# A change to a kernel

A Trainium2 kernel in raw Bass. Each change is traced through the code before it is run; then its result is given, and at the end why.

## The inputs

From the reference program:

~~~python
D_MODEL = 1024
BATCH = 1
SEQ = 2048
DEPTH = 1
HEAD_DIM = 64
FOX_HEADS = 8
FOX_WIDTH = FOX_HEADS * HEAD_DIM
DIFF_HEADS = 4
DIFF_V_DIM = 2 * HEAD_DIM
DIFF_WIDTH = DIFF_HEADS * DIFF_V_DIM
DIFF_QK_WIDTH = DIFF_HEADS * 2 * HEAD_DIM
MIX_WIDTH = FOX_WIDTH + DIFF_WIDTH
D_FF = 4 * D_MODEL
Q_BLOCK = 128
RMS_EPS = 1e-6
FORGET_BIAS_INIT = 3.0
LAMBDA_INIT_STD = 0.1
IN_SPLITS = (FOX_WIDTH, FOX_WIDTH, FOX_WIDTH, FOX_HEADS, DIFF_QK_WIDTH, DIFF_QK_WIDTH, DIFF_WIDTH)
IN_COLS = sum(IN_SPLITS)
kernel_name = "hybrid_fox_diffattn_block"
_drawn_inputs = setup_inputs
def setup_inputs(seed: int = 0) -> dict:
    key = jax.random.key(seed)
    ks = jax.random.split(key, 16)
    f32 = jnp.float32
    def gain(k, n):
        return 1.0 + 0.02 * jax.random.normal(k, (DEPTH, n), f32)
    return {
        "x": jax.random.normal(ks[0], (BATCH, SEQ, D_MODEL), f32),
        "g_pre_mix": gain(ks[1], D_MODEL),
        "w_in": jax.random.normal(ks[2], (DEPTH, D_MODEL, IN_COLS), f32) * D_MODEL ** -0.5,
        "b_forget": FORGET_BIAS_INIT + 0.1 * jax.random.normal(ks[3], (DEPTH, FOX_HEADS), f32),
        "lambda_q1": LAMBDA_INIT_STD * jax.random.normal(ks[4], (DEPTH, HEAD_DIM), f32),
        "lambda_k1": LAMBDA_INIT_STD * jax.random.normal(ks[5], (DEPTH, HEAD_DIM), f32),
        "lambda_q2": LAMBDA_INIT_STD * jax.random.normal(ks[6], (DEPTH, HEAD_DIM), f32),
        "lambda_k2": LAMBDA_INIT_STD * jax.random.normal(ks[7], (DEPTH, HEAD_DIM), f32),
        "g_subln": gain(ks[8], DIFF_V_DIM),
        "w_out": jax.random.normal(ks[9], (DEPTH, MIX_WIDTH, D_MODEL), f32) * MIX_WIDTH ** -0.5,
        "g_post_mix": gain(ks[10], D_MODEL),
        "g_pre_mlp": gain(ks[11], D_MODEL),
        "w_up": jax.random.normal(ks[12], (DEPTH, D_MODEL, D_FF), f32) * D_MODEL ** -0.5,
        "w_down": jax.random.normal(ks[13], (DEPTH, D_FF, D_MODEL), f32) * D_FF ** -0.5,
        "g_post_mlp": gain(ks[14], D_MODEL),
    }
def setup_inputs(seed=0):
    import zlib
    import numpy as np
    out = dict(_drawn_inputs(seed))
    spreads = {}
    factors = {'b_forget': 23.312,
     'g_subln': 3.849,
     'g_post_mix': 10.567,
     'g_pre_mlp': 37.481,
     'g_post_mlp': 60.904}
    for name, (base, spread) in spreads.items():
        noise = np.random.default_rng([zlib.crc32(name.encode()), seed]).standard_normal(out[name].shape)
        drawn = base * np.exp(spread * noise) if base else spread * noise
        out[name] = __import__('jax').numpy.asarray(drawn.astype(out[name].dtype))
    for name, factor in factors.items():
        out[name] = (out[name] * factor).astype(out[name].dtype)
    return out
~~~

## The kernel

This version passes the check below. Parts that the changes do not touch are left out, as marked.

~~~python
from collections import defaultdict, namedtuple
from contextlib import ExitStack
import concourse.bass as bass
from concourse import mybir
F32 = mybir.dt.float32
F32R = mybir.dt.float32r
ALU = mybir.AluOpType
ACT = mybir.ActivationFunctionType
AX = mybir.AxisListType
P = 128
D = 1024
S = 2048
KT = D // P
# ... lines 14 to 21 left out
FOX, DIFF = 0, 1
# ... lines 23 to 29 left out
    def sb(self, name, shape, dt=F32):
        return self.ctx.enter_context(self.nc.sbuf_tensor(f"{self.stage}_{name}", shape, dt))
    def ps(self, name, shape):
        return self.ctx.enter_context(self.nc.psum_tensor(f"{self.stage}_{name}", shape, F32))
    def sem(self, name):
        return self.ctx.enter_context(self.nc.semaphore(f"{self.stage}_{name}"))
# ... lines 36 to 48 left out
    for m, (what, n, rb) in enumerate(names):
# ... lines 50 to 55 left out
    last = {}
    for m, job in enumerate(jobs):
        last[job.what, job.n] = m
# ... lines 59 to 78 left out
def project(nc, x, g_pre_mix, w_in, b_forget, qk, vals, q_rows, k_rows):
# ... lines 80 to 83 left out
    OR = 4
# ... lines 85 to 91 left out
    before = {}
    on_bank = {}
    for m, job in enumerate(jobs):
        before[m] = on_bank.get(job.bank)
# ... lines 96 to 104 left out
        for n, part in enumerate(parts):
# ... lines 106 to 109 left out
    with ExitStack() as ctx:
        r = Room(nc, ctx, "pj")
        ident = r.sb("ident", [P, P])
# ... lines 113 to 170 left out
        def pair(t):
# ... lines 172 to 185 left out
        def split_to(z):
# ... lines 187 to 189 left out
            cols = slice(n * P, (n + 1) * P)
            return v_hi[:, :, cols], v_lo[:, :, cols]
        @block.sync
        def _(sp):
# ... lines 194 to 204 left out
            sp.dma_start(gain[:, :], g_pre_mix[0:1, :].to_broadcast([P, D])).then_inc(gain_loaded, 16)
# ... lines 206 to 227 left out
        def _(pool):
            def scale_row(t):
# ... lines 230 to 232 left out
                pool.tensor_tensor(rstd[:, t:t + 1], ms[:, t:t + 1], power[:, :], ALU.pow).then_inc(rstd_step, 1)
            def split_lo(z):
                hi, lo = split_to(z)
                pool.wait_ge(w_hi_ready, z + 1)
                pool.tensor_tensor(lo, raw[:, z % 2], f32(hi), ALU.subtract).then_inc(w_ready, 1)
            def segments(rows, h0, h1, k):
                return rows[k, h0:h1, :].rearrange("h (s j) -> (h s) j", j=SEG)
            pool.memset(ident[:, :], 0.0).then_inc(const_ready, 1)
# ... lines 241 to 278 left out
            for rows, k, src in ((q_rows, 1, zeros), (q_rows, 2, ones), (q_rows, 3, zeros),
                                 (k_rows, 0, negs), (k_rows, 1, zeros), (k_rows, 3, zeros)):
                pool.dma_start(segments(rows, H, H + D4, k), src[0:D4 * SEGS, :]).then_inc(rows_stored, 16)
            for rows, k, src in ((q_rows, 2, negs), (q_rows, 3, negs), (k_rows, 0, ones), (k_rows, 1, ones)):
                pool.dma_start(segments(rows, 0, H, k), src[:, :]).then_inc(rows_stored, 16)
            for piece in range(2, len(pieces)):
                if pieces[piece][0] == "val0" and pieces[piece][1] == 0:
                    for k, src, step in ((0, c_hi, GATES - 1), (1, c_lo, GATES)):
                        pool.wait_ge(gate_step, step)
                        pool.dma_start(segments(q_rows, 0, H, k), f32(src[:, :])).then_inc(rows_stored, 16)
                        pool.dma_start(segments(k_rows, 0, H, k + 2), f32(src[:, :])).then_inc(rows_stored, 16)
                split_lo(piece)
        @block.scalar
        def _(act):
# ... lines 293 to 299 left out
            def split_hi(z):
# ... lines 301 to 306 left out
                elif what == "val1":
                    act.wait_ge(multiplied, last_job["val", FOX] + 1)
                hi, _ = split_to(z)
                act.activation(hi, raw[:, z % 2], ACT.Copy).then_inc(w_hi_ready, 1)
            def store(job):
                act.wait_ge(evacuated, jobs.index(job) + 1)
                src = f32(out_sb[:, job.out % OR, :])
                if job.what == "logit":
                    act.dma_start(logits[:, :, job.rb * 512:(job.rb + 1) * 512].rearrange("z h n -> (z h) n"),
                                  src[0:2 * H, 0:512]).then_inc(stored[job.out % OR], 16)
                elif job.what == "qk":
                    act.dma_start(qk[job.n, :, :, job.rb * 512:(job.rb + 1) * 512].rearrange("z p n -> p z n"),
                                  src.rearrange("p (z n) -> p z n", z=2)).then_inc(stored[job.out % OR], 16)
                else:
                    act.dma_start(vals[job.n, :, job.rb * P:(job.rb + 1) * P, :].rearrange("i p c -> p i c"),
                                  src.rearrange("p (i c) -> p i c", c=256)).then_inc(stored[job.out % OR], 16)
# ... lines 323 to 327 left out
            for what, m, lo, hi in sequence:
                if what == "flip":
                    act.wait_ge(flipped, m + 1)
                    act.activation(h_hi[:, :, bass.ts(m, P)], pair(m), ACT.Copy).then_inc(h_hi_ready, 1)
# ... lines 332 to 359 left out
        def _(dve):
            def normalise(t):
# ... lines 362 to 364 left out
                dve.scalar_tensor_tensor(out=xn[:, t % 2, :], in0=xin[:, t % XR, :], scalar=rstd[:, t:t + 1],
                                         in1=gain[:, :], op0=ALU.mult, op1=ALU.mult).then_inc(xn_ready, 1)
# ... lines 367 to 427 left out
        def _(pe):
            pe.wait_ge(const_ready, 4)
            for what, m, lo, hi in sequence:
# ... lines 431 to 473 left out
                if hi == KT:
                    last.then_inc(multiplied, 1)
PROB_COLUMNS = 141 * 128
PRING = 4
# ... lines 478 to 484 stand in the diff
Turn = namedtuple("Turn", "n b j off end")
def attention_blocks():
    blocks, qb = [], 0
    for u in range(8):
        kind, i = u % 2, u // 2
        order = (0, 1, 2, 3) if kind == FOX else (1, 3, 2, 0)
        for J in order:
# ... lines 492 to 495 left out
def attention_scores(blocks):
    scores = []
    for b in blocks:
        for a in (3, 2, 1, 0):
            keys = (4 * b.J + a + 1) * P
            parts = 2 if keys > 1024 else 1
            for s in ((b.s,) if b.kind == FOX else (0, 1)):
                for part in range(parts):
                    lo = 1024 * part
# ... lines 505 to 515 left out
    places, former, owner, at = {}, {}, [None] * (PROB_COLUMNS // P), 0
# ... lines 517 to 526 left out
class Walk:
    def __init__(self):
        self.steps, self.number, self.lines = [], {}, {}
    def step(self, what, arg, engine, holds, urgency, after=(), result=None, line=None):
        n = len(self.steps)
        self.number[what, arg] = n
        line = (engine, line or what)
        after = [self.number[a] for a in after if a is not None]
        self.steps.append((what, arg, engine, holds, holds if result is None else result, urgency, after,
                           self.lines.get(line)))
        self.lines[line] = n
    def order(self):
        count = len(self.steps)
        missing, followers, heirs = [0] * count, defaultdict(list), {}
        for n, (_, _, _, _, _, _, after, ahead) in enumerate(self.steps):
# ... lines 542 to 555 left out
        while events:
# ... lines 557 to 560 left out
            for engine, waiting in able.items():
# ... lines 562 to 564 left out
                waiting.remove(n)
                what, arg, _, holds, result, _, _, _ = self.steps[n]
                begun.append((what, arg))
                free[engine] = now + holds
                events.setdefault(now + holds, [])
                events.setdefault(now + result + 0.05, []).append(n)
                if n in heirs:
                    lift(heirs[n])
# ... lines 573 to 581 stand in the diff
    walk = Walk()
    by_block, turns_of, parts_of = defaultdict(list), defaultdict(list), defaultdict(list)
    last_score, last_pv, last_q, q_blocks = {}, {}, {}, {}
    for b in blocks:
        q_blocks.setdefault(b.qb, b)
    for sc in scores:
        by_block[sc.b].append(sc)
        parts_of[sc.b, sc.a, sc.s].append(sc)
        last_q[blocks[sc.b].qb] = sc
        for p in pieces_of(sc):
            last_score[blocks[sc.b].u, p] = sc
    for t in turns:
        turns_of[t.b].append(t)
# ... lines 595 to 601 stand in the diff
            loaded.add((what, arg))
            walk.step(what, arg, "SP", holds, urgency, after, holds + 4, line=(what, arg))
    def load_piece(what, u, p, urgency):
        held = u - (2 if p < 2 else 1)
        user, last = ("score", last_score) if what == "load_k" else ("pv", last_pv)
        load(what, (u, p), urgency, [(user, last[held, p])] if held >= 0 else ())
    def variance(b, urgency):
        before = diffs.index(b) - 1
        walk.step("var", b, "PE", 0.25, urgency, [("o_sq", b), ring[-TRING]], 0.45, line="ring")
        walk.step("o_var", b, "DVE", 0.2, urgency,
# ... lines 612 to 626 stand in the diff
        for k, sc in enumerate(ahead):
            at = b.n - 1 + SPREAD * k / len(ahead) - LEAD - (EARLY if not fox and b.J == 3 else 0)
            parts, two, keys = parts_of[b.n, sc.a, sc.s], sc.parts == 2, sc.lo + sc.width
            for p in pieces_of(sc):
                load_piece("load_k", b.u, p, b.n - 2)
            walk.step("score", sc, "PE", 0.00089 * sc.width + 0.03, at + RUSH["score"],
# ... lines 633 to 646 left out
                after.append(("mix", tiles[-3]) if len(tiles) > 2 else None)
            walk.step("exp", sc, "ACT", 0.49 + 0.00083 * sc.width, at + RUSH["exp"], after)
            if sc.part and (fox or sc.s == 0):
                walk.step("fix", (b.n, sc.a), "POOL", 2.0, at + RUSH["fix"], [("corr", sc), ("exp", parts[0])])
            if not fox and sc.s == 1 and sc.part == sc.parts - 1:
                walk.step("chain", (b.n, sc.a), "DVE", 0.9 if two else 0.36, at + RUSH["chain"],
                          [("exp", sc), ("corr", sc) if two else None])
# ... lines 654 to 669 stand in the diff
                after = [("exp", sc) for sc in ahead] + [("fix", (b.n, a)) for a in range(4) if low]
            else:
                after = [("mix", (b.n, a)) for a in range(4)]
            after.append(ring[-TRING] if len(ring) >= TRING else None)
            ring.append(("lo", t))
            load_piece("load_v", b.u, t.j // 4, b.n - 1)
            walk.step("turn", t, "PE", 0.0012 * width, at + RUSH["turn"], after, 0.0012 * width + 0.17, line="ring")
            walk.step("hi", t, "ACT", 0.2 + 0.00083 * width, at + RUSH["hi"],
                      [("turn", t), ("pv", turns[t.n - PRING]) if t.n >= PRING else None])
            walk.step("lo", t, "DVE", 0.16 + 0.00104 * width, at + RUSH["lo"], [("hi", t)], line="ring")
            cost = (0.0009 if fox else 0.00135) * width
# ... lines 681 to 688 stand in the diff
        else:
            d = diffs.index(b)
# ... lines 691 to 700 stand in the diff
    scores = attention_scores(blocks)
    turns = attention_turns(blocks)
# ... lines 703 to 715 stand in the diff
    last_score = {sc.b: sc for sc in scores}
    top_no = {sc.g: n for n, sc in enumerate(sc for sc in scores if sc.part == 1)}
    fix_no = {at: n + 1 for n, at in enumerate((sc.b, sc.a) for sc in scores
                                              if sc.part == 1 and (blocks[sc.b].kind == FOX or sc.s == 0))}
    tile_no, chain_done, mix_done = {}, {}, {}
    chains, mixes = 0, {True: 0, False: 0}
    for sc in scores:
# ... lines 723 to 737 left out
    with ExitStack() as ctx:
# ... lines 739 to 742 left out
        q2 = r.sb("q2", [P, 2, 2, 512], F32R)
        v_sb = r.sb("v_sb", [P, 6, 4, 256], F32R)
        probs = r.sb("probs", [P, PROB_COLUMNS])
        probs1 = r.sb("probs1", [P, 2, S])
# ... lines 747 to 753 stand in the diff
        ident = f32(ident_r[:, :])
        mask_q = r.sb("mask_q", [P, P], F32R)
        mean = r.sb("mean", [P, 1])
        half_power = r.sb("half_power", [P, 4])
        inverse = r.sb("inverse", [P, 4])
        nmax = r.sb("nmax", [P, SETS, 4, 2, 2])
        rsum = r.sb("rsum", [P, SETS, 4, 2, 2])
        top = r.sb("top", [P, SETS, 4, 2])
# ... lines 762 to 768 stand in the diff
        nlam = r.sb("nlam", [P, 1])
        gsub = r.sb("gsub", [P, 1])
        made = o_sq[:, 0:2 * P].rearrange("p (a n) -> p a n", n=P)
        lam_in = o_sq[:, 2 * P:4 * P].rearrange("p (a d) -> p a d", d=HD)
        ps_s = r.ps("ps_s", [P, 2, 1024])
        ps_t = r.ps("ps_t", [P, TRING, 512])
# ... lines 775 to 786 left out
        exped = r.sem("exped")
        fixed = r.sem("fixed")
        chained = r.sem("chained")
        mixed = r.sem("mixed")
# ... lines 791 to 805 stand in the diff
        block = ctx.enter_context(nc.Block())
        def tile(sc):
            at = places[sc.b, sc.a] + sc.lo
            return probs[:, at:at + sc.width]
# ... lines 810 to 816 left out
        def _(sp):
            for what, arg in steps:
                if what == "load_k":
                    u, p = arg
                    kind, i, n = u % 2, u // 2, k_slot(u, p)
                    held = u - (2 if p < 2 else 1)
                    if held >= 0:
                        sp.wait_ge(scored, max(sc.g for sc in scores if blocks[sc.b].u == held
# ... lines 825 to 827 left out
                    cols = slice(512 * p, 512 * p + 512)
                    src = qk[(4 if kind == FOX else 12) + i, :, :, cols].rearrange("z (s r) n -> z r s n", s=2)
                    sp.dma_start(f32(k1[0:64, n]), src[0]).then_inc(k_loaded[n], 16)
                    sp.dma_start(f32(k1[64:P, n]), src[0]).then_inc(k_loaded[n], 16)
                    sp.dma_start(f32(k2[64:P, n]), src[1]).then_inc(k_loaded[n], 16)
                    if kind == FOX:
                        sp.dma_start(f32(k2[0:4, n]), k_rows[:, 2 * i:2 * i + 2, cols]).then_inc(k_loaded[n], 16)
# ... lines 835 to 838 left out
                elif what == "load_q":
                    b, n = arg, arg.qb % 2
                    if b.qb >= 2:
                        sp.wait_ge(scored, max(sc.g for sc in scores if blocks[sc.b].qb == b.qb - 2) + 1)
                    else:
                        sp.wait_ge(const_pool, 1)
                    cols = slice(512 * b.J, 512 * b.J + 512)
                    src = qk[(0 if b.kind == FOX else 8) + b.i, :, :, cols].rearrange("z (s r) n -> z r s n", s=2)
                    sp.dma_start(f32(q1[0:64, n]), src[0]).then_inc(q_loaded[n], 16)
                    sp.dma_start(f32(q1[64:P, n]), src[1]).then_inc(q_loaded[n], 16)
                    sp.dma_start(f32(q2[64:P, n]), src[0]).then_inc(q_loaded[n], 16)
# ... lines 850 to 856 left out
                elif what == "load_v":
                    u, p = arg
                    held = u - (2 if p < 2 else 1)
                    if held >= 0:
                        sp.wait_ge(p_used, max(t.n for t in turns if blocks[t.b].u == held and t.j // 4 == p) + 1)
# ... lines 862 to 891 stand in the diff
                sp.wait_ge(o_stored[s], 16 * ((len(pairs) + ORING - 1 - s) // ORING))
        @block.gpsimd
        def _(pool):
            pool.memset(f32(q2[0:64, :, :, :]), 0.0).then_inc(const_pool, 1)
# ... lines 896 to 898 left out
            pool.memset(half_power[:, :], -0.5).then_inc(const_pool, 1)
            pool.memset(inverse[:, :], -1.0).then_inc(const_pool, 1)
# ... lines 901 to 906 left out
            def row_link(ins):
                steps_done[0] += 1
                ins.then_inc(row_step, 1)
                pool.wait_ge(row_step, steps_done[0])
            for what, arg in steps:
                if what == "fix":
                    n, a = arg
                    low = probs[:, places[n, a]:places[n, a] + 1024]
                    first, second = (sc for sc in scores if (sc.b, sc.a) == arg and side(sc) == 0)
                    pool.wait_ge(corrected, top_no[second.g] + 1)
                    pool.wait_ge(exped, first.g + 1)
                    pool.tensor_tensor(low, low, corr[:, n % SETS, a, 0:1].to_broadcast([P, 1024]), ALU.mult)\
                        .then_inc(fixed, 1)
                elif what == "mix" and arg[1] not in DVE_TILES:
# ... lines 921 to 925 left out
                    if keys > 1024:
# ... lines 927 to 929 left out
                        pool.tensor_tensor(one[:, 0:1024], one[:, 0:1024],
                                           factor[:, par, a, 1:2].to_broadcast([P, 1024]), ALU.mult).then_inc(mixed, 1)
# ... lines 932 to 938 left out
                    else:
                        pool.tensor_tensor(one[:, 0:keys], one[:, 0:keys],
                                           factor[:, par, a, 0:1].to_broadcast([P, keys]), ALU.mult).then_inc(mixed, 1)
                        pool.wait_ge(mixed, base - 1)
                        pool.tensor_tensor(probs[:, at:at + keys], probs[:, at:at + keys], one[:, 0:keys],
                                           ALU.add).then_inc(mixed, 1)
# ... lines 945 to 954 stand in the diff
                                                        corr[:, par, :, 0], ALU.mult))
                            row_link(pool.tensor_tensor(total[:, par, :, 0], total[:, par, :, 0],
                                                        rsum[:, par, :, 0, 1], ALU.add))
# ... lines 958 to 983 stand in the diff
                act.wait_ge(const_pool, 3)
                act.dma_start(lam_in[:, n, :], v[0:1, :].to_broadcast([P, HD])).then_inc(const_loaded, 16)
            act.dma_start(gsub[:, :], g_subln.rearrange("o d -> d o")).then_inc(const_loaded, 16)
# ... lines 987 to 989 left out
            for what, arg in steps:
                if what == "corr":
                    sc, par, s = arg, arg.b % SETS, side(arg)
                    act.wait_ge(topped, top_no[sc.g] + 1)
                    act.activation(corr[:, par, sc.a, s:s + 1], nmax[:, par, sc.a, s, 0:1], ACT.Exp, scale=-1.0,
                                   bias=top[:, par, sc.a, s:s + 1]).then_inc(corrected, 1)
# ... lines 996 to 1002 stand in the diff
                        act.wait_ge(maxed, sc.g + 1)
                        bias = nmax[:, par, sc.a, s, 0:1]
                    else:
# ... lines 1006 to 1010 left out
                    act.activation(out, ps_s[:, sc.g % 2, 0:sc.width], ACT.Exp, bias=bias,
                                   accum_out=rsum[:, par, sc.a, s, sc.part:sc.part + 1]).then_inc(exped, 1)
                elif what == "hi":
                    t, at = arg, ring_at["turn", arg]
                    act.wait_ge(x_ready, at + 1)
# ... lines 1016 to 1019 left out
                elif what == "o_half":
                    f = fox_no[arg.n]
                    act.wait_ge(p_used, last_turn[arg.n].n + 1)
                    if arg.n:
                        act.wait_ge(o_free, arg.n)
                    act.activation(o_half[:, :], ps_o[64:P, :], ACT.Copy).then_inc(o_half_ready, 1)
                elif what == "o_sq":
                    d = diff_no[arg.n]
                    act.wait_ge(p_used, last_turn[arg.n].n + 1)
                    if d:
                        act.wait_ge(x_ready, ring_at["var", diffs[d - 1]] + 1)
                    act.activation(o_sq[:, :], ps_o[:, :], ACT.Square).then_inc(o_squared, 1)
        @block.vector
        def _(dve):
# ... lines 1034 to 1046 left out
            dve.tensor_scalar(gsub[:, :], gsub[:, :], 1.0 - LAM_INIT, None, ALU.mult).then_inc(const_dve, 1)
# ... lines 1048 to 1054 left out
            for what, arg in steps:
# ... lines 1056 to 1064 left out
                elif what == "lo":
                    t, at = arg, ring_at["turn", arg]
                    dve.wait_ge(hi_ready, t.n + 1)
                    dve.tensor_tensor(p_lo[:, t.n % PRING, t.off:512], ps_t[:, at % TRING, t.off:512],
                                      f32(p_hi[:, t.n % PRING, t.off:512]), ALU.subtract).then_inc(x_free, 1)
                elif what == "chain":
# ... lines 1071 to 1073 left out
                    sums = rsum[:, par, a, :, 0]
                    if last.parts == 2:
                        dve.wait_ge(corrected, top_no[last.g] + 1)
                        sums = total[:, par, a, :]
# ... lines 1078 to 1088 left out
                elif what == "mix" and arg[1] in DVE_TILES:
# ... lines 1090 to 1093 left out
                    if keys > 1024:
                        dve.scalar_tensor_tensor(out=probs[:, at + 1024:at + keys], in0=one[:, 1024:keys],
                                                 scalar=factor[:, par, a, 0:1], in1=probs[:, at + 1024:at + keys],
                                                 op0=ALU.mult, op1=ALU.add).then_inc(mixed_dve, 1)
# ... lines 1098 to 1103 left out
                elif what == "o_add":
                    n, q = arg.n, arg.qb
                    if q >= ORING:
                        dve.wait_ge(o_stored[q % ORING], 16 * (q // ORING))
                    if arg.kind == FOX:
                        dve.wait_ge(o_half_ready, fox_no[n] + 1)
                        dve.tensor_tensor(o_sb[64 * arg.s:64 * arg.s + 64, q % ORING, :], ps_o[0:64, :], o_half[:, :],
                                          ALU.add).then_inc(o_free, 1)
                    else:
# ... lines 1113 to 1122 stand in the diff
                                             in1=ps_t[:, at % TRING, 0:4], op0=ALU.mult, op1=ALU.add).then_inc(x_free, 1)
        @block.tensor
        def _(pe):
            pe.wait_ge(const_dve, 2)
            seen = set()
# ... lines 1128 to 1131 left out
            for what, arg in steps:
# ... lines 1133 to 1157 left out
                elif what == "turn":
# ... lines 1159 to 1168 left out
                    if at >= TRING:
                        pe.wait_ge(x_free, at - TRING + 1)
# ... lines 1171 to 1173 left out
                    last.then_inc(x_ready, 1)
                elif what == "pv":
                    t, b = arg, blocks[arg.b]
                    p, ring = t.j // 4, t.n % PRING
# ... lines 1178 to 1180 left out
                    if start and b.n >= 1:
                        pe.wait_ge(o_free, b.n)
                    pe.wait_ge(x_free, ring_at["turn", t] + 1)
# ... lines 1184 to 1194 left out
                elif what == "var":
                    at = ring_at["var", arg]
                    pe.wait_ge(o_squared, diff_no[arg.n] + 1)
                    pe.wait_ge(x_free, at - TRING + 1)
# ... lines 1199 to 1204 stand in the diff
        r = Room(nc, ctx, "mo")
        w_hi = r.sb("w_hi", [P, KT, D], F32R)
        w_lo = r.sb("w_lo", [P, KT, D], F32R)
        m_raw = r.sb("m_raw", [P, 2, KT, P])
# ... lines 1209 to 1217 left out
        ident = r.sb("ident", [P, P])
# ... lines 1219 to 1250 left out
        def _(sp):
# ... lines 1252 to 1254 left out
            sp.dma_start(g_post[:, :], g_post_mix[0:1, :].to_broadcast([P, D])).then_inc(gains_loaded, 16)
            sp.dma_start(g_pre[:, :], g_pre_mlp[0:1, :].to_broadcast([P, D])).then_inc(gains_loaded, 16)
# ... lines 1257 to 1268 left out
        def _(pool):
            pool.memset(ident[:, :], 0.0).then_inc(const_ready, 1)
# ... lines 1271 to 1276 left out
            with pool.Fori(0, RT) as t:
                for n in range(2):
# ... lines 1279 to 1282 left out
                    pool.tensor_tensor(rstd[:, n, bass.ds(t, 1)], ss[:, n, bass.ds(t, 1)], power[:, :],
                                       ALU.pow).then_inc(rstd_step, 1)
# ... lines 1285 to 1328 left out
        def _(dve):
# ... lines 1330 to 1338 left out
            def norms(i, s, t):
                dve.wait_ge(rstd_step, 4 * t + 2)
                dve.wait_ge(x2_stored[s], 16 * (i + 1))
                dve.scalar_tensor_tensor(out=y[:, s, :], in0=acc[:, s, :], scalar=rstd[:, 0, bass.ds(t, 1)],
                                         in1=g_post[:, :], op0=ALU.mult, op1=ALU.mult).then_inc(y_step, 1)
# ... lines 1344 to 1346 left out
            def pre_norm(i, s, t):
                dve.wait_ge(rstd_step, 4 * t + 4)
                dve.scalar_tensor_tensor(out=xn[:, s, :], in0=y[:, s, :], scalar=rstd[:, 1, bass.ds(t, 1)],
                                         in1=g_pre[:, :], op0=ALU.mult, op1=ALU.mult).then_inc(xn_ready, 1)
# ... lines 1351 to 1379 left out
        def _(pe):
            pe.sem_inc(multiplied, 2)
            def multiply_first():
                pe.wait_ge(m_ready, 3)
                for k in range(KT):
                    pe.wait_ge(w_ready, k + 1)
                    for lhs, rhs in ((m_hi, w_hi), (m_hi, w_lo), (m_lo, w_hi)):
                        for b in range(D // 512):
                            cols = slice(b * 512, (b + 1) * 512)
# ... lines 1389 to 1392 left out
            def multiply(i, s, t):
# ... lines 1394 to 1396 left out
                for b in range(D // 512):
                    cols = slice(b * 512, (b + 1) * 512)
# ... lines 1399 to 1404 left out
            def transpose(s, t):
                pe.wait_ge(xn_ready, t + 3)
                pe.wait_ge(h_ready, t + 1)
                for k in range(KT):
                    last = pe.transpose(flip[:, s, k * P:(k + 1) * P], xn[:, s, k * P:(k + 1) * P], ident[:, :])
                last.then_inc(flipped, 1)
# ... lines 1411 to 1420 left out
def mlp(nc, h_hi, h_lo, h2T, w_up, w_down, x2, g_post_mlp, out):
# ... lines 1422 to 1430 left out
    with ExitStack() as ctx:
# ... lines 1432 to 1491 left out
        def row(n):
            return ((1 - n // ST) * ST + n % ST) * P
        def first(c):
# ... lines 1495 to 1500 left out
        def _(sp):
# ... lines 1502 to 1512 left out
            def load_x(n):
                if n >= XS:
                    sp.wait_ge(stored[n % XS], 16 * (n // XS))
                sp.dma_start(xres[:, n % XS, :], x2[row(n):row(n) + P, :]).then_inc(x_loaded[n % XS], 16)
# ... lines 1517 to 1548 left out
        def _(pool):
# ... lines 1550 to 1552 left out
            def lo_up(n):
                for f in range(FT):
                    cols = slice(f * P, (f + 1) * P)
# ... lines 1556 to 1558 left out
            def lo_down(n):
                for half in range(2):
                    cols = slice(half * 512, (half + 1) * 512)
# ... lines 1562 to 1606 left out
        def _(act):
            act.sem_inc(relued, 4)
            def hi_up(n, f, early=False):
                cols = slice(f * P, (f + 1) * P)
# ... lines 1611 to 1616 left out
            def hi_down(n, early):
                act.wait_ge(dn_loaded, 16 * (n + 1))
                for half in range(2):
                    cols = slice(half * 512, (half + 1) * 512)
# ... lines 1621 to 1655 left out
        def _(dve):
# ... lines 1657 to 1679 left out
            def down(w, c, s):
# ... lines 1681 to 1684 left out
                for b, (t, half) in enumerate(by_tile if final(c) else by_half):
                    g = n * YB + b
                    cols = slice(half * 512, (half + 1) * 512)
# ... lines 1688 to 1705 left out
        def _(pe):
            pe.sem_inc(up_done, UB)
            pe.sem_inc(dn_done, 2 * YB)
            def up(w, c, s):
                n = w * NC + c
                for b in range(UB):
# ... lines 1712 to 1714 left out
                    cols = slice(f * P, (f + 1) * P)
# ... lines 1716 to 1728 left out
            def down(w, c, s):
# ... lines 1730 to 1732 left out
                for b, (t, half) in enumerate(by_tile if final(c) else by_half):
                    g = n * YB + b
                    cols = slice(half * 512, (half + 1) * 512)
# ... lines 1736 to 1750 left out
def hybrid_block(nc, x, g_pre_mix, w_in, b_forget, lambda_q1, lambda_k1, lambda_q2, lambda_k2,
                 g_subln, w_out, g_post_mix, g_pre_mlp, w_up, w_down, g_post_mlp, out):
    qk = nc.dram_tensor("qk", [16, 2, P, S], F32).ap()
# ... lines 1754 to 1769 left out
def kernel(**inputs):
# ... lines 1771 to 1776 left out
    for name in _INS:
        a = _np.ascontiguousarray(inputs[name])
        arrays[f"in_{name}_dram"] = a
        args.append(nc.dram_tensor(f"in_{name}_dram", a.shape, _mybir.dt.from_np(a.dtype), kind="ExternalInput").ap())
    args.append(nc.dram_tensor("out_0_dram", (1, S, D), _mybir.dt.float32, kind="ExternalOutput").ap())
# ... lines 1782 to 1784 left out
~~~

## The check

Each version is built for the chip and then run in the instruction-level simulator with its race detector on. The run must end, and the outputs must be finite and agree with the reference within bounds. A version can fail by a data race, a semaphore race, a deadlock, NaN or inf, wrong values, a read of memory that it has not written, or a refusal by the build. The simulator fills memory that was never written with NaN and refuses most reads of bytes that still belong to an earlier tile.

## Change 1, to the kernel above

~~~diff
--- before.py
+++ after.py
@@ -478,7 +478,7 @@
 TRING = 3
 SETS = 6
 ORING = 3
-VAR_LAG = 5
+SPREAD_LAG, VAR_LAG, POW_LAG = 2, 3, 5
 DVE_TILES = (0,)
 Block = namedtuple("Block", "n kind i J s u qb")
 Score = namedtuple("Score", "g b a s part parts lo width last")
@@ -573,9 +573,9 @@
         assert len(begun) == count, (len(begun), count)
         self.ends = now
         return begun
-RUSH = {"score": -1.22, "max": -0.39, "corr": 0.1, "exp": 0.11, "fix": 0.34, "chain": -0.49, "mix": 0.53,
-        "turn": 0.12, "hi": 0.1, "lo": -0.23, "pv": 0.25}
-SPREAD, LEAD, EARLY = 1.06, 0.49, 0.72
+RUSH = {"score": -0.98, "max": -0.24, "corr": 0.23, "exp": 0.27, "fix": -0.06, "chain": -0.22, "mix": 0.63,
+        "turn": 0.04, "hi": 0.14, "lo": -0.12, "pv": 0.25}
+SPREAD, LEAD, EARLY = 1.31, 0.45, 0.94
 def pieces_of(sc):
     return range(sc.lo // 512, (sc.lo + sc.width + 511) // 512)
 def attention_steps(blocks, scores, turns):
@@ -595,7 +595,8 @@
         last_pv[blocks[t.b].u, t.j // 4] = t
     diffs = [b for b in blocks if b.kind == DIFF]
     _, former = probability_columns(blocks)
-    ring, tiles, loaded = [], [], set()
+    ring, tiles, loaded, due = [], [], set(), []
+    pairs = [[b for b in blocks if b.qb == q] for q in range(blocks[-1].qb + 1)]
     def load(what, arg, urgency, after=()):
         holds = 0.6 if what == "load_v" else 2.6
         if (what, arg) not in loaded:
@@ -612,15 +613,26 @@
                   [("var", b), ("rows", b), ("o_pow", diffs[before]) if before >= 0 else None], line="ring")
         ring.append(("o_var", b))
         walk.step("o_pow", b, "POOL", 1.1, urgency,
-                  [("o_var", b), ("row_out", blocks[b.n - 4]) if b.n >= 4 else None])
-        walk.step("row_out", b, "SP", 0.6, urgency, [("o_pow", b)], 10.0, line=("row_out", b.n % 4))
-        finish([b], urgency)
-    def finish(pair, urgency):
-        q = pair[0].qb
-        walk.step("row_in", q, "SP", 0.6, urgency,
-                  [("row_out", b) for b in pair] + [("o_scale", q - 2) if q >= 2 else None], 6.0, line=("row_in", q % 2))
-        walk.step("o_scale", q, "POOL", 1.3, urgency, [("row_in", q)] + [("o_add", b) for b in pair])
+                  [("o_var", b), ("spread", b.qb - 2) if b.qb >= 2 else None])
+    def finish(q, urgency):
+        pair = pairs[q]
+        walk.step("spread", q, "PE", 0.5, urgency,
+                  [("rows" if b.kind == FOX else "o_pow", b) for b in pair] + [ring[-TRING]],
+                  0.7, line="ring")
+        walk.step("o_scale", q, "DVE", 0.7, urgency, [("spread", q)] + [("o_add", b) for b in pair], line="ring")
+        ring.append(("o_scale", q))
         walk.step("store", q, "SP", 0.6, urgency, [("o_scale", q)], 6.0, line=("store", q % ORING))
+    def advance(urgency, all_of_them=False):
+        for item in list(due):
+            item[2] -= 1
+            if item[2] > 0 and not all_of_them:
+                continue
+            due.remove(item)
+            if item[0] == "var":
+                variance(item[1], urgency)
+                due.append(["spread", item[1].qb, POW_LAG])
+            else:
+                finish(item[1], urgency)
     for b in blocks:
         ahead, mine, fox = by_block[b.n], turns_of[b.n], b.kind == FOX
         load("load_q", q_blocks[b.qb], b.n - 2, [("score", last_q[b.qb - 2])] if b.qb >= 2 else ())
@@ -654,16 +666,10 @@
                 walk.step("mix", (b.n, sc.a), *(("DVE", 0.3 + 0.0016 * keys) if sc.a in DVE_TILES else
                                                 ("POOL", (0.8 if two else 0.4) + 0.0043 * keys)), at + RUSH["mix"],
                           [("chain", (b.n, sc.a)), ("fix", (b.n, sc.a)) if two else None])
-        held = blocks[b.n - 4] if b.n >= 4 else None
-        if fox:
-            walk.step("rows", b, "POOL", 1.5, b.n - 1 + SPREAD,
-                      [("exp", ahead[-1]), ("corr", ahead[-1]) if ahead[-1].part else None,
-                       ("row_out", held) if held else None])
-            walk.step("row_out", b, "SP", 0.6, b.n, [("rows", b)], 10.0, line=("row_out", b.n % 4))
-        else:
+        if not fox:
             d = diffs.index(b)
             walk.step("rows", b, "POOL", 0.25, b.n - 1 + SPREAD,
-                      [("chain", (b.n, 0)), ("o_var", diffs[d - 4]) if d >= 4 else None])
+                      [("chain", (b.n, 0)), ("o_var", diffs[d - 4]) if d >= 4 else None], line="squares")
         for k, t in enumerate(mine):
             at, width, low = b.n + k / len(mine), 512 - t.off, t.j < 8 and b.J >= 2
             if fox:
@@ -681,8 +687,11 @@
             walk.step("pv", t, "PE", cost, at + 2 / len(mine) + RUSH["pv"],
                       [("lo", t), ("load_v", (b.u, t.j // 4)), ("o_add", blocks[b.n - 1]) if k == 0 and b.n else None],
                       cost + 0.2)
-            if b.n and blocks[b.n - 1].kind == DIFF and k == min(VAR_LAG, len(mine) - 1):
-                variance(blocks[b.n - 1], at)
+            advance(at)
+        if fox:
+            walk.step("rows", b, "POOL", 2.0, b.n + 0.3,
+                      [("exp", ahead[-1]), ("corr", ahead[-1]) if ahead[-1].part else None,
+                       ("spread", b.qb - 2) if b.qb >= 2 else None])
         end = b.n + 1 + 2 / len(mine)
         if fox:
             walk.step("o_half", b, "ACT", 0.6, end, [("pv", mine[-1])])
@@ -691,10 +700,13 @@
             walk.step("o_sq", b, "ACT", 0.6, end, [("pv", mine[-1]), ("var", diffs[d - 1]) if d else None])
         walk.step("o_add", b, "DVE", 0.69, end, [("o_half" if fox else "o_sq", b),
                                                 ("store", b.qb - ORING) if b.qb >= ORING else None])
-        if fox and b.s == 1:
-            finish([blocks[b.n - 1], b], end)
+        if not fox:
+            due.append(["var", b, VAR_LAG])
+        elif b.s == 1:
+            due.append(["spread", b.qb, SPREAD_LAG])
         if b is blocks[-1]:
-            variance(b, end)
+            while due:
+                advance(end, True)
     return walk.order()
 def attend(nc, qk, vals, q_rows, k_rows, lams, g_subln, mixT):
     blocks = attention_blocks()
@@ -703,13 +715,12 @@
     steps = attention_steps(blocks, scores, turns)
     places, former = probability_columns(blocks)
     pairs = [[b for b in blocks if b.qb == q] for q in range(blocks[-1].qb + 1)]
-    col_rows = nc.dram_tensor("col_rows", [KT, 2, S], F32).ap()
     fox_no = {b.n: n for n, b in enumerate(b for b in blocks if b.kind == FOX)}
     diffs = [b for b in blocks if b.kind == DIFF]
     diff_no = {b.n: n for n, b in enumerate(diffs)}
     ring_at, ring = {}, 0
     for what, arg in steps:
-        if what in ("turn", "var"):
+        if what in ("turn", "var", "spread"):
             ring_at[what, arg] = ring
             ring += 1
     last_turn = {t.b: t for t in turns}
@@ -747,7 +758,6 @@
         p_hi = r.sb("p_hi", [P, PRING, 512], F32R)
         p_lo = r.sb("p_lo", [P, PRING, 512], F32R)
         o_sb = r.sb("o_sb", [P, ORING, 512])
-        recips = r.sb("recips", [P, 2, 512])
         o_half = r.sb("o_half", [64, 512])
         o_sq = r.sb("o_sq", [P, 512])
         ident_r = r.sb("ident_r", [P, P], F32R)
@@ -762,7 +772,8 @@
         corr = r.sb("corr", [P, SETS, 4, 2])
         total = r.sb("total", [P, SETS, 4, 2])
         factor = r.sb("factor", [P, SETS, 4, 2])
-        row = r.sb("row", [P, 4, 4])
+        row = r.sb("row", [P, 2, 4])
+        wide = r.sb("wide", [P, 2, 4, 2, 64])
         squares = r.sb("squares", [P, 4, 4])
         var = r.sb("var", [P, 4])
         lam_s = r.sb("lam_s", [P, 4])
@@ -791,15 +802,13 @@
         mixed_dve = r.sem("mixed_dve")
         row_step = r.sem("row_step")
         summed = r.sem("summed")
-        row_out = [r.sem(f"row_out{n}") for n in range(4)]
+        squared = r.sem("squared")
         x_ready = r.sem("x_ready")
         x_free = r.sem("x_free")
         hi_ready = r.sem("hi_ready")
         p_used = r.sem("p_used")
         o_half_ready = r.sem("o_half_ready")
-        row_in = [r.sem(f"row_in{n}") for n in range(2)]
         o_free = r.sem("o_free")
-        o_scaled = r.sem("o_scaled")
         o_squared = r.sem("o_squared")
         o_pow = r.sem("o_pow")
         o_stored = [r.sem(f"o_stored{s}") for s in range(ORING)]
@@ -862,30 +871,9 @@
                     sp.dma_start(f32(v_sb[:, k_slot(u, p)]),
                                  vals[u % 2, u // 2, 512 * p:512 * p + 512, :].rearrange("(t k) c -> k t c", k=P))\
                       .then_inc(v_loaded[k_slot(u, p)], 16)
-                elif what == "row_out":
-                    n = arg.n
-                    if arg.kind == FOX:
-                        sp.wait_ge(summed, n + 1)
-                    else:
-                        sp.wait_ge(o_pow, diff_no[n] + 1)
-                    to = col_rows[arg.i if arg.kind == FOX else 4 + arg.i, arg.s, 512 * arg.J:512 * arg.J + 512]
-                    sp.dma_start(to.rearrange("(a q) -> q a", q=P), row[:, n % 4, :], allow_slow_non_contiguous=True)\
-                      .then_inc(row_out[n % 4], 16)
-                elif what == "row_in":
-                    q, first = arg, pairs[arg][0]
-                    cols = slice(512 * first.J, 512 * first.J + 512)
-                    for b in pairs[q]:
-                        sp.wait_ge(row_out[b.n % 4], 16 * (b.n // 4 + 1))
-                    if q >= 2:
-                        sp.wait_ge(o_scaled, q - 1)
-                    if first.kind == FOX:
-                        src = col_rows[first.i, :, cols].unsqueeze(1).to_broadcast([2, 64, 512])
-                    else:
-                        src = col_rows[4 + first.i, 0:1, cols].to_broadcast([P, 512])
-                    sp.dma_start(recips[:, q % 2, :], src).then_inc(row_in[q % 2], 16)
                 elif what == "store":
                     q, first = arg, pairs[arg][0]
-                    sp.wait_ge(o_scaled, q + 1)
+                    sp.wait_ge(x_free, ring_at["spread", q] + 1)
                     sp.dma_start(mixT[first.i + (0 if first.kind == FOX else 4), :, 512 * first.J:512 * first.J + 512],
                                  o_sb[:, q % ORING, :]).then_inc(o_stored[q % ORING], 16)
             for s in range(ORING):
@@ -945,10 +933,11 @@
                 elif what == "rows":
                     b, par = arg, arg.n % SETS
                     if b.kind == FOX:
-                        out = row[:, b.n % 4, :]
                         pool.wait_ge(exped, last_score[b.n].g + 1)
-                        if b.n >= 4:
-                            pool.wait_ge(row_out[b.n % 4], 16 * (b.n // 4))
+                        if b.s == 1:
+                            pool.wait_ge(summed, fox_no[b.n])
+                        if b.qb >= 2:
+                            pool.wait_ge(x_ready, ring_at["spread", b.qb - 2] + 1)
                         if last_score[b.n].parts == 2:
                             pool.wait_ge(corrected, top_no[last_score[b.n].g] + 1)
                             row_link(pool.tensor_tensor(total[:, par, :, 0], rsum[:, par, :, 0, 0],
@@ -958,26 +947,22 @@
                             sums = total[:, par, :, 0]
                         else:
                             sums = rsum[:, par, :, 0, 0]
-                        pool.tensor_tensor(out, sums, inverse[:, :], ALU.pow).then_inc(summed, 1)
+                        row_link(pool.tensor_tensor(row[:, b.qb % 2, :], sums, inverse[:, :], ALU.pow))
+                        pool.tensor_copy(wide[:, b.qb % 2, :, b.s, :],
+                                         row[:, b.qb % 2, :].unsqueeze(2).to_broadcast([P, 4, 64])).then_inc(summed, 1)
                     else:
                         d = diff_no[b.n]
                         sums = total[:, par, :, 0] if last_score[b.n].parts == 2 else rsum[:, par, :, 0, 0]
                         pool.wait_ge(chained, chain_done[b.n, 0])
                         if d >= 4:
                             pool.wait_ge(x_free, ring_at["var", diffs[d - 4]] + 1)
-                        pool.tensor_tensor(squares[:, d % 4, :], sums, sums, ALU.mult).then_inc(summed, 1)
-                elif what == "o_scale":
-                    q = arg
-                    pool.wait_ge(row_in[q % 2], 16 * (q // 2 + 1))
-                    pool.wait_ge(o_free, pairs[q][-1].n + 1)
-                    pool.tensor_tensor(o_sb[:, q % ORING, :], o_sb[:, q % ORING, :], recips[:, q % 2, :], ALU.mult)\
-                        .then_inc(o_scaled, 1)
+                        pool.tensor_tensor(squares[:, d % 4, :], sums, sums, ALU.mult).then_inc(squared, 1)
                 elif what == "o_pow":
-                    n = arg.n
+                    q = arg.qb
                     pool.wait_ge(x_free, ring_at["var", arg] + 1)
-                    if n >= 4:
-                        pool.wait_ge(row_out[n % 4], 16 * (n // 4))
-                    pool.tensor_tensor(row[:, n % 4, :], var[:, :], half_power[:, :], ALU.pow).then_inc(o_pow, 1)
+                    if q >= 2:
+                        pool.wait_ge(x_ready, ring_at["spread", q - 2] + 1)
+                    pool.tensor_tensor(row[:, q % 2, :], var[:, :], half_power[:, :], ALU.pow).then_inc(o_pow, 1)
         @block.scalar
         def _(act):
             for n, v in enumerate(lams):
@@ -996,7 +981,10 @@
                 elif what == "exp":
                     sc, par, s = arg, arg.b % SETS, side(arg)
                     if sc.a == 3 and sc.part == 0 and s == 0 and sc.b >= SETS:
-                        act.wait_ge(summed, sc.b - SETS + 1)
+                        if blocks[sc.b - SETS].kind == FOX:
+                            act.wait_ge(summed, fox_no[sc.b - SETS] + 1)
+                        else:
+                            act.wait_ge(squared, diff_no[sc.b - SETS] + 1)
                     if sc.part == 0 and s == 0 and former[sc.b, sc.a] is not None:
                         act.wait_ge(x_ready, ring_at["turn", last_turn[former[sc.b, sc.a]]] + 1)
                     if sc.part == 0:
@@ -1113,10 +1101,16 @@
                         dve.wait_ge(o_squared, diff_no[n] + 1)
                         dve.tensor_scalar(o_sb[:, q % ORING, :], ps_o[:, :], gsub[:, :], None, ALU.mult)\
                            .then_inc(o_free, 1)
+                elif what == "o_scale":
+                    q, at = arg, ring_at["spread", arg]
+                    dve.wait_ge(x_ready, at + 1)
+                    dve.wait_ge(o_free, pairs[q][-1].n + 1)
+                    dve.tensor_tensor(o_sb[:, q % ORING, :], ps_t[:, at % TRING, :], o_sb[:, q % ORING, :], ALU.mult)\
+                       .then_inc(x_free, 1)
                 elif what == "o_var":
                     at, d = ring_at["var", arg], diff_no[arg.n]
                     dve.wait_ge(x_ready, at + 1)
-                    dve.wait_ge(summed, arg.n + 1)
+                    dve.wait_ge(squared, d + 1)
                     if d:
                         dve.wait_ge(o_pow, d)
                     dve.scalar_tensor_tensor(out=var[:, :], in0=squares[:, d % 4, :], scalar=EPS,
@@ -1199,6 +1193,20 @@
                     for a in range(4):
                         last = pe.matmul(ps_t[:, at % TRING, a:a + 1], o_sq[:, a * P:(a + 1) * P], mean[:, :],
                                          start=True, stop=True)
+                    last.then_inc(x_ready, 1)
+                elif what == "spread":
+                    q, at, first = arg, ring_at["spread", arg], pairs[arg][0]
+                    if first.kind == FOX:
+                        pe.wait_ge(summed, fox_no[pairs[q][1].n] + 1)
+                    else:
+                        pe.wait_ge(o_pow, diff_no[first.n] + 1)
+                    pe.wait_ge(x_free, at - TRING + 1)
+                    for a in range(4):
+                        if first.kind == FOX:
+                            factors = wide[:, q % 2, a].rearrange("p s r -> p (s r)")
+                        else:
+                            factors = row[:, q % 2, a:a + 1].to_broadcast([P, P])
+                        last = pe.transpose(ps_t[:, at % TRING, a * P:(a + 1) * P], factors, ident)
                     last.then_inc(x_ready, 1)
 def mix_out(nc, mixT, w_out, x, g_post_mix, g_pre_mlp, x2, h2T, rows_hi, rows_lo):
     with ExitStack() as ctx:
~~~

### Trace

1. Hunks in order.
 - Constants: `VAR_LAG = 5` becomes `SPREAD_LAG, VAR_LAG, POW_LAG = 2, 3, 5`. `RUSH`, `SPREAD`, `LEAD` and `EARLY` get new numbers (schedule only).
 - `attention_steps`: new `due` and `pairs`. `row_out`/`row_in` steps go. `spread` (PE, line "ring") and `o_scale` (now DVE, line "ring") come, and `advance` creates them. FOX `rows` is created after the turns, and DIFF `rows` takes line "squares".
 - `attend`: DRAM `col_rows` goes, and "spread" counts in `ring_at`.
 - SBUF: `recips` goes, `row` shrinks to [P,2,4], `wide` [P,2,4,2,64] comes.
 - Semaphores: `row_out`, `row_in`, `o_scaled` go; `squared` comes; `summed` counts FOX only.
 - SP: `store` waits on `x_free`. Pool: `rows` and `o_pow` change. ACT: the first `exp` waits on one of two semaphores. DVE: `o_scale`, `o_var`. PE: `spread` writes a `ps_t` bank.

2. Space. `wide` is 2·4·2·64·4 = 4096 B per partition and `recips` was 2·512·4 = 4096 B. `row` falls from 64 to 32 B. No growth.

3. Does every `walk.step` dependency exist when named? `self.number[a]` raises otherwise. FOX units have 8 blocks and DIFF units 4, so qb 0..3 are n 0..7, qb 4..7 are n 8..11, and qb 8 is n 12, 13. The assumption of 4(J+1) turns per block fits the key count `(4 * b.J + a + 1) * P`; the function's full body is left out.
 - FOX n=4 (qb 2) needs spread 0, due two turns after n=1, inside n=2. Present.
 - DIFF order J = 1,3,2,0 gives 8,16,12,4 turns. A DIFF spread comes 3+5 = 8 turns after its block, since the item appended inside `advance` is missed by `list(due)` that time.
 - n=10 (qb 6): var at turn 3 of n=11, counter 4 after turn 4, then four turns of n=12 finish it. `rows` of n=12 needs spread 6 and stands after that turn loop. Present, exactly in time.
 - n=11 (qb 7): var at turn 3 of n=12, spread at turn 4 of n=13. `rows` of n=14 (qb 9) needs spread 7. Present.
 - `o_pow` of n=11 needs spread 5, made in n=10. `o_add` of n=14 needs store 6, made in n=12; `o_add` of n=12 needs store 5. Present.
 - Last: after n=47 `due` holds spread 30 and var 47. The first `advance(end, True)` does both and appends spread 31; the second empties it.

4. Ring indices. Does slot reuse still match? Each PE ring step is paired with one DVE step: turn/lo, var/o_var, spread/o_scale. Both lists share line "ring" on their engine and are created in the same order, so the k-th `x_ready` and k-th `x_free` belong to ring entry k. For a spread at index `at`, `ring[-TRING]` is entry at-3, matching `pe.wait_ge(x_free, at - TRING + 1)`. The first spread follows turns of n=0, 1 and 2 (4+4+2), so the wait is positive without a guard. The store's `x_free` value at+1 is the increment of `o_scale` itself. Closed.

5. Can the ring stall? `o_scale` waits `x_ready` at+1 and `o_free` n+1. Its `o_add` steps were created before `finish`, are in its `after`, and need pvs of turns already in the ring, a store three pairs back and, for DIFF, the preceding DIFF block's `var`, also already in the ring. Nothing it needs sits behind it in the ring. `spread` names rows or `o_pow`; `o_pow` names `o_var` and spread q-2; FOX `rows` names exp, corr and spread qb-2. These are the waits in the engine code, so the begun order satisfies them.

6. FOX factors on Pool. `row_link(pool.tensor_tensor(row[...], sums, inverse[:, :], ALU.pow))` waits for completion before `tensor_copy` reads `row`. For s=1, could the pow overwrite `row[:, qb % 2, :]` while s=0's copy reads it? `pool.wait_ge(summed, fox_no[b.n])` includes s=0's copy (n=0 raises 1, and n=1 with fox_no 1 waits for 1). Closed. Both copies fill `wide[:, slot, :, 0/1, :]` before spread waits `fox_no[pairs[q][1].n] + 1`: pair 0 waits 2.

7. Slot reuse of `row` and `wide`. Slot 0 of `wide` was last read at spread 2 when qb 8 writes it; the wait is `x_ready` of spread 6, later on the same PE line, so it covers spread 2. The TensorE page of the Trainium skill says matmuls start and end in program order, so reaching that count means the earlier transposes are over. DIFF reads `row` directly on PE, and `o_pow` or FOX `rows` of q+2 waits spread q. Closed.

8. Values of `spread`. A transpose gives out[m, c] = factors[c, m]. FOX: m = 64s+r, so rows 64s..64s+63 of columns a·128+c receive 1/sum of query c, tile a, head s. `o_add` writes that head at `o_sb[64 * arg.s:64 * arg.s + 64, ...]`. DIFF: a [P,1] column broadcast to [P,P] puts the same factor on all rows. The old path used "(a q) -> q a", the same query map. Four outputs of 128 fp32 fill one 2 KiB bank; the PSUM page of the Trainium skill notes that four transposes in one bank, each clearing the bits, are fine because nothing accumulates.

9. Operands. `factors` and `ident` are fp32. The step-0 read is only an element step in the free dimension. `o_scale` has one PSUM input, `ps_t`, and one SBUF input, obeying VectorE's single-PSUM-input rule; in place on `o_sb`, elements coincide. Pool touches SBUF only: `unsqueeze(2).to_broadcast([P, 4, 64])` matches the [P,4,64] output.

10. `summed` split. `summed` users were row_out, exp and o_var among printed lines; all changed. For block b-6, FOX waits `fox_no + 1`, DIFF waits `diff_no + 1`. FOX rows share line "rows" and DIFF rows share "squares", so each count follows block order. `rsum` of b is read before its row_link pow ends or before the squares product ends, so the next `accum_out` is safe. `total` follows the same chain. Whether the walk's exp step names rows of b-6 is in left-out lines.

11. `o_sb` and `var`. `o_add` of q waits store q-3; `o_scale` waits both `o_add` completions through `o_free`; store waits `o_scale`. `var` is rewritten only after `o_pow` d, and `squares[d % 4]` after var d-4. `o_sq` names `var` of the preceding DIFF block, created at turn 3 of the next block, and every block has at least 4 turns. Removed waits on `row_out`, `row_in` and `o_scaled` guarded only removed buffers or have the replacements above.

12. Finding. No ordering gap or missing producer appears in printed lines. The riskiest new access is PE reading `wide`/`row` while Pool refills the slot, closed by `pool.wait_ge(x_ready, ring_at["spread", b.qb - 2] + 1)`. Remaining doubt: the retuned schedule against left-out dependencies, and the builder's handling of the broadcast transpose. The forecast is a pass.

Verdict before the run: it passes the check (chance of passing: 83 in 100).

### Result

The version passed the check. It also gave the right result on a Trainium2 chip.

## Why change 1 passed

A near version failed with a data race:

~~~text
RaceCondition: Single-core race (core 0)
WRITE(at_row) without proper synchronization with prior op READ(at_row) which is Pool instruction #110, but this WRITE is only synchronized with Pool instructions through #109.
Prior Instruction I-4516 :  PL TensorCopy wait:S[at_row_step]>=1 out=[dt.float32@at_wide_set:[[1024, 128], [128, 4], [1, 64]]] in=[dt.float32@at_row_set:[[8, 128], [1, 4], [0, 64]]]  update:S[at_summed]++1
Current Instruction I-4518 :  PL TensorTensor wait:S[at_exped]>=8 out=[dt.float32@at_row_set:[[8, 128], [1, 4]]] in=[dt.float32@at_rsum_set+16:[[96, 128], [4, 4]], dt.float32@at_inverse_set:[[4, 128], [1, 4]]] op=AluOpType.pow  update:S[at_row_step]++1
~~~

From that version to this one:

~~~diff
--- before.py
+++ after.py
@@ -574,7 +574,7 @@
         self.ends = now
         return begun
-RUSH = {"score": -1.22, "max": -0.7, "corr": 0.23, "exp": 0.25, "fix": -0.06, "chain": 0.11, "mix": 0.53,
-        "turn": 0.12, "hi": 0.07, "lo": -0.12, "pv": 0.25}
-SPREAD, LEAD, EARLY = 1.23, 0.49, 0.0
+RUSH = {"score": -0.98, "max": -0.24, "corr": 0.23, "exp": 0.27, "fix": -0.06, "chain": -0.22, "mix": 0.63,
+        "turn": 0.04, "hi": 0.14, "lo": -0.12, "pv": 0.25}
+SPREAD, LEAD, EARLY = 1.31, 0.45, 0.94
 def pieces_of(sc):
     return range(sc.lo // 512, (sc.lo + sc.width + 511) // 512)
@@ -935,4 +935,6 @@
                     if b.kind == FOX:
                         pool.wait_ge(exped, last_score[b.n].g + 1)
+                        if b.s == 1:
+                            pool.wait_ge(summed, fox_no[b.n])
                         if b.qb >= 2:
                             pool.wait_ge(x_ready, ring_at["spread", b.qb - 2] + 1)
~~~

The easiest place to break was Pool's `rows` branch. Both heads of a pair share one slot, `row[:, b.qb % 2, :]`: each head's pow writes it, and each head's `tensor_copy` reads it into `wide`. In a block with one part `row_link` waits only for the pow, since the copy increments `summed`, not `row_step`. So in a block with one part nothing in `row_link` orders head 0's copy before head 1's pow.

The line that does is `pool.wait_ge(summed, fox_no[b.n])` under `if b.s == 1:`. For n=1 it waits for 1, which is head 0's copy.

The near version lacks it, and its message names the pair. I-4516, the TensorCopy, reads `at_row_set` and raises `at_summed`. I-4518, head 1's pow, writes the same bytes after waiting only for `at_exped>=8`, the two blocks' eight scores. It counts as synchronized through #109, while the copy is #110. The rule comes from the message: program order on Pool does not count as ordering between these two. That version on a chip: not run.

Across pairs, the wait on `ring_at["spread", b.qb - 2]` covers slot reuse, because that spread itself waits for both copies or for `o_pow`. This version ran right on the chip.

The trace in hindsight. Step 6 decided it: it asked whether head 1's pow could overwrite `row` while head 0's copy reads, and closed that with the `summed` wait the near version lacked. Step 3 assumed 4(J+1) turns per block, and step 10 left open whether the exp step names rows of b-6; both rested on left-out lines. The pass settles that the walk builds and the run ends. The broadcast transpose doubted in step 12 was accepted and gave right values, on the chip too.

To carry over. When a Pool scratch slot gains a reader whose completion goes to a different semaphore from the slot's writes, check that the slot's next writer on Pool is ordered after that reader, not only after the previous write.
